# A change to a kernel

A Trainium2 kernel in Tile for eight cores. Each change is traced through the code before it is run; then its result is given, and at the end why.

## The inputs

From the reference program:

~~~python
D_MODEL = 1024
BATCH = 1
SEQ = 512
DEPTH = 1
DEC_BATCH = 1
DEC_SEQ = 1024
PAST_LEN = 128
HEAD_DIM = 64
N_HEADS = D_MODEL // HEAD_DIM
A_HEADS = N_HEADS // 2
A_KV_HEADS = 2
A_GROUP = A_HEADS // A_KV_HEADS
A_RADIUS = 128
B_HEADS = N_HEADS - A_HEADS
B_DILATIONS = ((128, 1), (512, 4), (2048, 16))
A_WIDTH = A_HEADS * HEAD_DIM
A_KV_WIDTH = A_KV_HEADS * HEAD_DIM
B_WIDTH = B_HEADS * HEAD_DIM
MIX_WIDTH = A_WIDTH + B_WIDTH
IN_WIDTH = A_WIDTH + 2 * A_KV_WIDTH + 3 * B_WIDTH
N_EXPERTS = 16
N_GROUPS = 4
EXPERTS_PER_GROUP = N_EXPERTS // N_GROUPS
TOP_K = 2
D_EXPERT = 256
D_SHARED = 256
DEEPNORM_ALPHA = (2 * DEPTH) ** 0.25
DEEPNORM_BETA = (8 * DEPTH) ** -0.25
LN_EPS = 1e-5
RMS_EPS = 1e-6
kernel_name = "hybrid_bidir_window_dilated_moe_encoder"
_drawn_inputs = setup_float32
def setup_float32(seed: int = 0) -> dict:
    key = jax.random.key(0)
    ks = jax.random.split(key, 22)
    nrm = jax.random.normal
    f32 = jnp.float32
    col_scale = jnp.concatenate([
        jnp.ones((A_WIDTH + A_KV_WIDTH,), f32),
        jnp.full((A_KV_WIDTH,), DEEPNORM_BETA, f32),
        jnp.ones((2 * B_WIDTH,), f32),
        jnp.full((B_WIDTH,), DEEPNORM_BETA, f32)])
    return {
        "x_prompt": nrm(ks[0], (BATCH, SEQ, D_MODEL), f32),
        "x_sample": nrm(ks[1], (DEC_BATCH, DEC_SEQ, D_MODEL), f32),
        "w_in": nrm(ks[2], (DEPTH, D_MODEL, IN_WIDTH), f32) * D_MODEL ** -0.5 * col_scale,
        "sink_a": nrm(ks[3], (DEPTH, A_HEADS), f32),
        "norm_a": 1.0 + 0.02 * nrm(ks[4], (DEPTH, A_WIDTH), f32),
        "norm_b": 1.0 + 0.02 * nrm(ks[5], (DEPTH, B_WIDTH), f32),
        "w_out": nrm(ks[6], (DEPTH, MIX_WIDTH, D_MODEL), f32) * MIX_WIDTH ** -0.5 * DEEPNORM_BETA,
        "ln1_g": 1.0 + 0.02 * nrm(ks[7], (DEPTH, D_MODEL), f32),
        "ln1_b": 0.02 * nrm(ks[8], (DEPTH, D_MODEL), f32),
        "w_router": nrm(ks[9], (D_MODEL, N_EXPERTS), f32) * D_MODEL ** -0.5,
        "router_bias": 0.01 * nrm(ks[10], (N_EXPERTS,), f32),
        "w_gate": nrm(ks[11], (DEPTH, N_EXPERTS, D_MODEL, D_EXPERT), f32) * D_MODEL ** -0.5,
        "w_up": nrm(ks[12], (DEPTH, N_EXPERTS, D_MODEL, D_EXPERT), f32) * D_MODEL ** -0.5,
        "w_down": nrm(ks[13], (DEPTH, N_EXPERTS, D_EXPERT, D_MODEL), f32) * D_EXPERT ** -0.5 * DEEPNORM_BETA,
        "ws_gate": nrm(ks[14], (DEPTH, D_MODEL, D_SHARED), f32) * D_MODEL ** -0.5,
        "ws_up": nrm(ks[15], (DEPTH, D_MODEL, D_SHARED), f32) * D_MODEL ** -0.5,
        "ws_down": nrm(ks[16], (DEPTH, D_SHARED, D_MODEL), f32) * D_SHARED ** -0.5 * DEEPNORM_BETA,
        "ln2_g": 1.0 + 0.02 * nrm(ks[17], (DEPTH, D_MODEL), f32),
        "ln2_b": 0.02 * nrm(ks[18], (DEPTH, D_MODEL), f32),
    }
def setup_float32(seed=0):
    import zlib
    import numpy as np
    out = dict(_drawn_inputs(seed))
    spreads = {}
    factors = {}
    for name, (base, spread) in spreads.items():
        noise = np.random.default_rng([zlib.crc32(name.encode()), seed]).standard_normal(out[name].shape)
        drawn = base * np.exp(spread * noise) if base else spread * noise
        out[name] = __import__('jax').numpy.asarray(drawn.astype(out[name].dtype))
    for name, factor in factors.items():
        out[name] = (out[name] * factor).astype(out[name].dtype)
    return out
def setup_inputs():
    return {k: jnp.asarray(v).astype(jnp.bfloat16) for k, v in setup_float32(0).items()}
~~~

## The kernel

This version passes the check below. Parts that the changes do not touch are left out, as marked.

~~~python
import contextlib
import ml_dtypes
import numpy as np
import concourse.bass as bass
from concourse import mybir
from concourse.replica_groups import get_cc_xor_peer_info
BF = mybir.dt.bfloat16
F32 = mybir.dt.float32
OP = mybir.AluOpType
AF = mybir.ActivationFunctionType
AX = mybir.AxisListType
ALL = ("core_a", "core_b", "hbm")
CAP = 48
ALPHA = 2.0 ** 0.25
GROUPS = [list(range(8))]
STREAM = {False: {}, True: {"stream": "slow"}}
TOK = ((0, 128), (1, 64))
# ... lines 18 to 35 left out
        for kb in range(2):
# ... lines 37 to 70 left out
def kernel(tc, ins, outs):
    nc = tc.nc
    pid = nc.partition_id()
    V, A, P, T = nc.vector, nc.scalar, nc.gpsimd, nc.tensor
# ... lines 75 to 79 left out
    def attention_true_max(cp, mixT, qT, kv, vk, V1, sink, ident):
        with tc.psum_pool(name="tmp", bufs=2) as pp, tc.sbuf_pool(name="tms", bufs=2, side="right") as sb:
# ... lines 82 to 87 left out
            for hd in range(2):
                part = slice(64 * hd, 64 * hd + 64)
                keys = kv if hd == 0 else vk
                vals = slice(0, 64) if hd == 0 else slice(128, 192)
                bias = sb.tile([128, 1920], F32, name="bias", bufs=1)
                nc.sync.dma_start(out=bias[:], in_=ds_d[1 + hd])
                V.scalar_tensor_tensor(out=bias[:], in0=dist[:], scalar=slope[:, hd:hd + 1], in1=bias[:], op0=OP.mult, op1=OP.add)
                for seq in range(2):
                    base, L = 512 * seq, 512 * (seq + 1)
                    for qb in range(L // 128):
                        sm = sb.tile([128, 1024], F32, name="sm")
                        for c in range(0, L, 512):
                            ps = pp.tile([128, 512], F32, name="ps")
# ... lines 101 to 125 left out
    def body(slow, bad):
        A.preload_act_table_set("natural_log_exp_and_others")
        with tc.sbuf_pool(name="const", bufs=1) as cp:
# ... lines 129 to 136 left out
            xoT = cp.tile([128, 8, 192], BF, name="xoT")
# ... lines 138 to 156 left out
            g1T = cp.tile([128, 2, 8], BF, name="g1T")
# ... lines 158 to 165 left out
            ident = cb[:, 0:128]
            bd = cb[:, 128:256]
            ut = cb[:, 256:384]
# ... lines 169 to 172 left out
            ndiag = cf[:, 16:32].rearrange("p (i j) -> p i j", i=4)
# ... lines 174 to 184 left out
            lnp = cp.tile([128, 4, 1024], BF, name="lnp")
            for i, nm in enumerate(["ln1_g", "ln1_b", "ln2_g", "ln2_b"]):
                held.append(lambda i=i, nm=nm: nc.sync.dma_start(out=lnp[:, i, :], in_=ins[nm][0, :].partition_broadcast(128)))
            lnq = cp.tile([128, 4, 512], BF, name="lnq")
# ... lines 189 to 191 left out
            wsg = cp.tile([128, 8, 256], BF, name="wsg")
            wsu = cp.tile([128, 8, 256], BF, name="wsu")
            wsd = cp.tile([128, 2, 1024], BF, name="wsd")
            held.append(lambda: nc.sync.dma_start(out=wsg[:], in_=ins["ws_gate"][0].rearrange("(t p) f -> p t f", p=128)))
            held.append(lambda: nc.sync.dma_start(out=wsu[:], in_=ins["ws_up"][0].rearrange("(t p) f -> p t f", p=128)))
            held.append(lambda: nc.sync.dma_start(out=wsd[:], in_=ins["ws_down"][0].rearrange("(t p) f -> p t f", p=128)))
            wg = cp.tile([128, 2, 8, 256], BF, name="wg")
            wu = cp.tile([128, 2, 8, 256], BF, name="wu")
            wd = cp.tile([128, 2, 2, 1024], BF, name="wd")
            nrmf = cp.tile([128, 8], F32, name="nrmf")
            P.tensor_scalar(out=nrmf[:], in0=nrm[:], scalar1=1.0 / ALPHA, scalar2=None, op0=OP.mult)
# ... lines 203 to 210 stand in the diff
            V.memset(lzero[:], 0.0)
            lsink = cp.tile([128, 128], BF, name="lsink")
            V.memset(lsink[:], 0.0)
            V.tensor_copy(out=lsink[0:1, 64:128], in_=esink[0:1, :].to_broadcast([1, 64]))
            V.tensor_tensor(out=lsink[32:33, 64:128], in0=esink[32:33, :].to_broadcast([1, 64]), in1=lsink[0:1, 64:128], op=OP.subtract)
# ... lines 216 to 224 stand in the diff
            wl = cp.tile([128, 2, 16], BF, name="wl")
            wlr = cp.tile([128, 8, 32], BF, name="wlr")
            wlr2 = cp.tile([128, 8, 32], BF, name="wlr2")
            def a2a(dst, src, pat, kind="rearrange"):
                with tc.collective(replica_groups=GROUPS, shared_outs=[dst], sems=1, **STREAM[slow]) as cc:
                    (recv,) = cc.sems
                    inc = cc.remote_dma_broadcast_einops(dst, src, remote_sem=recv, **{kind: pat})
                    cc.wait_inc(recv, inc, acquire=[dst])
            def a2a_pieces(steps, dst, pat):
                with tc.collective(replica_groups=GROUPS, shared_outs=dst, sems=len(steps), **STREAM[slow]) as cc:
                    sent = []
                    for recv, step in zip(cc.sems, steps):
                        to, src = step()
                        sent.append((recv, cc.remote_dma_broadcast_einops(to, src, remote_sem=recv, rearrange=pat), to))
                    for recv, inc, to in sent:
                        cc.wait_inc(recv, inc, acquire=[to])
            def gather(cc, recv, dst, src, stores):
                for arm in tc.SwitchCoreId([mybir.EngineType.Pool, mybir.EngineType.SP], n=256):
                    rank = arm.logical % 8
                    if rank == 0:
                        cc.wait_entry_barrier(synchronizes=[dst])
                        total = 0
                        for r in range(1, 8):
                            total += bin(get_cc_xor_peer_info(arm.logical + r, r, node_id_4=arm.node_id_4).peer_dma_mask).count("1")
                        cc.wait_inc(recv, total, acquire=[dst])
                        for o, x in stores:
                            nc.sync.dma_start(out=o, in_=x)
                    else:
                        to = get_cc_xor_peer_info(arm.logical, rank, node_id_4=arm.node_id_4)
                        cc.remote_dma(dst[:, rank - 1:rank], src, remote_sem=recv, pid=to.peer_pid,
                                      routing_id=to.peer_routing_id, dma_engine_mask=to.peer_dma_mask)
            def transposes(dst, full, packed, ti):
                if ti == 0:
                    for t in range(8):
                        T.transpose(dst[:, t], full[:, t * 128:t * 128 + 128], ident)
                    return [(slice(4 * k, 4 * k + 4), dst[:, 4 * k:4 * k + 4]) for k in range(2)]
                for t in range(4):
                    T.transpose(dst[:, 2 * t:2 * t + 2].rearrange("p a n -> p (a n)"), packed[:, t * 128:t * 128 + 128], ident)
                return [(slice(4 * k, 4 * k + 4), dst[:].rearrange("p (t k) n -> p k t n", k=2)[:, k]) for k in range(2)]
            last_pv = []
            def keep_warm(pool, n, tag, after):
                w = pool.tile([128, 512], F32, name="warm", tag=tag)
                with tc.issue_after(after.ins):
                    for _ in range(n):
                        T.matmul(w[:], lzero[:], ones[:], start=True, stop=True)
            def hold(dma, ins):
                tc.add_manual_dep(dma.ins, ins.ins.name, mybir.DependencyInfo(mybir.DependencyClass.Sync, mybir.DependencyReason.DATA), reason="after the exchange")
# ... lines 272 to 288 left out
            with tc.psum_pool(name="pj", bufs=2) as pj, tc.psum_pool(name="sp", bufs=3) as sp, \
# ... lines 290 to 295 left out
                for g in range(2):
                    ps = pj.tile([128, 192], F32, name="kvp", tag="pj")
# ... lines 298 to 305 left out
                def project(ch):
                    c = slice(ch * 512, ch * 512 + 512)
                    for g, dst in ((0, qT), (1, vk)):
                        ps = pj.tile([128, 512], F32, name="proj", tag="pj")
# ... lines 310 to 351 left out
                def head_b(seq):
# ... lines 353 to 378 left out
                    else:
                        ps = []
# ... lines 381 to 416 left out
                got_kv = P.tensor_copy(out=kv[:, 0:512].rearrange("p (j c) -> p j c", c=8), in_=kvr[:, :, 128:192].rearrange("p c j -> p j c"))
# ... lines 418 to 420 left out
                vtrans(V4[:, 4:12, 64:128], key4(vk, 1), lo_)
                vtrans(V1[:, 4:12, 128:192], [vk[:, i * 128:i * 128 + 128] for i in range(4, 12)], lo_)
                woT = ap.tile([128, 8, 128], BF, name="woT")
                pst = pj.tile([128, 8, 128], BF, name="wot", tag="pj")
# ... lines 425 to 441 stand in the diff
                    hold(load(), arrived)
                if not slow:
                    head_b(1)
                vtrans(V1[:, :, 0:64], [kv[:, i * 128:i * 128 + 128] for i in range(12)], hi_)
                if not slow:
# ... lines 447 to 453 stand in the diff
            gsum = cp.tile([128, 2], F32, name="gsum")
            V.tensor_reduce(out=gsum[:, 0:1], in_=guard[:], axis=AX.X, op=OP.add)
# ... lines 456 to 461 stand in the diff
                sc = mp.tile([128, 2, 16], F32, name="sc")
                def halves_of(z, ti):
                    return [z[:, 0], z[:, 1]] if ti == 0 else [z[:]]
                def moments(parts, mv):
                    st = mp.tile([128, 2, 6], F32, name="st", bufs=2)
                    for h, part in enumerate(parts):
                        V.bn_stats(out=st[:, h], in_=part)
                    if len(parts) == 1:
                        P.tensor_copy(out=st[0:64, 1], in_=st[64:128, 0])
                        V.tensor_copy(out=st[64:128, 1], in_=st[0:64, 0])
                    V.bn_aggr(out=mv, in_=st[:])
# ... lines 473 to 494 stand in the diff
                sq = mp.tile([128, 8, 192], BF, name="sq")
                mxn = mp.tile([128, 8, 192], BF, name="mxn")
                rstd = mp.tile([128, 192], F32, name="rstd")
                bi = mp.tile([128, 2, 16], F32, name="bi")
                mask = mp.tile([128, 2, 16], BF, name="mask")
                gates = mp.tile([128, 2, 16], F32, name="gates")
                pm1 = mp.tile([128, 2, 16], BF, name="pm1")
                S = mp.tile([128, 2, 2, 8, CAP], BF, name="S")
# ... lines 503 to 513 left out
                def swiglu(out, pg, pu, shape, scale=None):
                    t = mp.tile([128] + shape, BF, name="sw%d" % shape[-1], bufs=2)
                    silus.append(A.activation(out=t[:], in_=pg, func=AF.Silu))
                    if scale is None:
                        V.tensor_tensor(out=out, in0=t[:], in1=pu, op=OP.mult)
                    else:
                        V.scalar_tensor_tensor(out=out, in0=t[:], scalar=scale, in1=pu, op0=OP.mult, op1=OP.mult)
# ... lines 521 to 562 stand in the diff
                            T.matmul(zps[0][:, h], l, wo[:, r, h * 512:h * 512 + 512], start=False, stop=(r == 7), skip_group_check=True)
                        T.matmul(lg[0], l, wlr2[:, r], start=False, stop=(r == 7), skip_group_check=True)
                    for r in range(8):
# ... lines 566 to 585 stand in the diff
                    def rank_parts(src, n, nm, eng):
                        cmp = mp.tile([128, n, 4, 4], BF, name="cmp" + nm)
                        eq = mp.tile([128, n, 4, 4], BF, name="eq" + nm)
                        bj = src.unsqueeze(2).to_broadcast([128, n, 4, 4])
                        bi_ = src.unsqueeze(3).to_broadcast([128, n, 4, 4])
                        V.tensor_tensor(out=eq[:], in0=bj, in1=bi_, op=OP.is_equal)
                        eng.tensor_tensor(out=eq[:], in0=eq[:], in1=tri.unsqueeze(1).to_broadcast([128, n, 4, 4]), op=OP.mult)
                        V.tensor_tensor(out=cmp[:], in0=bj, in1=bi_, op=OP.is_gt)
                        return cmp, eq
                    def rank_finish(cmp, eq, n, nm):
                        rk = mp.tile([128, n, 4], F32, name="rk" + nm)
                        V.tensor_tensor(out=cmp[:], in0=cmp[:], in1=eq[:], op=OP.add)
                        V.tensor_reduce(out=rk[:], in_=cmp[:], axis=AX.X, op=OP.add)
# ... lines 599 to 609 stand in the diff
                    gsel = mp.tile([128, 8], F32, name="gsel")
                    V.tensor_scalar(out=gsel[:], in0=rkg[:].rearrange("p t g -> p (t g)"), scalar1=0.5, scalar2=None, op0=OP.is_lt)
                    V.scalar_tensor_tensor(out=mask[:].rearrange("p t (g i) -> p (t g) i", i=4), in0=rk[:], scalar=1.5,
                                           in1=gsel[:].unsqueeze(2).to_broadcast([128, 8, 4]), op0=OP.is_lt, op1=OP.mult)
# ... lines 614 to 624 stand in the diff
                    V.tensor_tensor(out=gv[:], in0=sc[:], in1=mask[:], op=OP.mult)
                    V.tensor_reduce(out=gden[:], in_=gv[:], axis=AX.X, op=OP.add)
                    V.reciprocal(out=gden[:], in_=gden[:])
                    V.scalar_tensor_tensor(out=gates[:], in0=gv[:], scalar=1.0 / ALPHA, in1=gden[:].unsqueeze(2).to_broadcast([128, 2, 16]), op0=OP.mult, op1=OP.mult)
                def count_bad(pool):
                    V.tensor_reduce(out=badv[:, 0:1], in_=pm1[:].rearrange("p t e -> p (t e)"), axis=AX.X, op=OP.max)
                    V.tensor_scalar(out=badv[:, 1:2], in0=badv[:, 0:1], scalar1=CAP + 0.5, scalar2=None, op0=OP.is_gt)
                    V.tensor_tensor(out=badv[:, 2:3], in0=badv[:, 1:2], in1=gsum[:, 1:2], op=OP.subtract)
                    V.tensor_scalar(out=badb[:], in0=badv[:, 2:3], scalar1=1.0, scalar2=None, op0=OP.add)
                    badp = pool.tile([128, 1], F32, name="badp", bufs=1)
                    T.matmul(badp[:], ones[:, 0:128], badb[:], start=True, stop=True)
                    V.tensor_copy(out=badc[:], in_=badp[:].to_broadcast([128, 2]))
                G = mp.tile([128, 8, 192], BF, name="G")
                h = mp.tile([128, 2, 2, 8, 64], BF, name="h")
                P.memset(h[:], 0.0)
                Ys = mp.tile([128, 8, 1024], BF, name="Ys")
                Yr = mp.tile([128, 8, 1024], BF, name="Yr")
# ... lines 642 to 657 stand in the diff
                    o1, o0 = outs[1][0].rearrange("(p r) d -> p r d", p=128), outs[0][0].rearrange("(p r) d -> p r d", p=64)
# ... lines 659 to 666 stand in the diff
                                nc.sync.dma_start(out=o, in_=x)
                        return
# ... lines 669 to 686 stand in the diff
                    XS = [qp.tile([128, 8, 8 * CAP + 2 * e], BF, name="XS%d" % e) for e in range(2)]
                    XR = [qp.tile([128, 8, 8 * CAP + 2 * e], BF, name="XR%d" % e) for e in range(2)]
                    def slot_view(X):
                        return X[:, :, 0:8 * CAP].rearrange("p s (t c) -> p s t c", c=CAP)
                    with tc.psum_pool(name="dp", bufs=4) as dp:
                        def dispatch(e):
                            if rd + e:
                                build_s(e, rd)
# ... lines 695 to 706 stand in the diff
                                P.tensor_copy(out=XS[1][:, :, 8 * CAP:8 * CAP + 2], in_=badc[:].unsqueeze(1).to_broadcast([128, 8, 2]))
# ... lines 708 to 728 stand in the diff
                            for ft in range(2):
                                pg = ep2.tile([128, 8, CAP], F32, name="pg")
                                pu = ep2.tile([128, 8, CAP], F32, name="pu")
                                for t in range(8):
                                    T.matmul(pg[:], wg[:, e, t, ft * 128:ft * 128 + 128], xr[:, :, t, :], start=(t == 0), stop=(t == 7))
                                for t in range(8):
                                    T.matmul(pu[:], wu[:, e, t, ft * 128:ft * 128 + 128], xr[:, :, t, :], start=(t == 0), stop=(t == 7))
                                swiglu(h[:, e, ft, :, 0:CAP], pg[:], pu[:], [8, CAP])
                    if not slow:
                        badf = mp.tile([128, 1], F32, name="badf")
# ... lines 739 to 751 stand in the diff
                                py = yp.tile([128, 512], F32, name="py")
                                for e in range(2):
                                    for ft in range(2):
                                        T.matmul(py[e * 64:e * 64 + 64, 0:m], h[:, e, ft, s], wd[:, e, ft, pc], start=(ft == 0), stop=(ft == 1))
                                if s % 2:
                                    V.tensor_copy(out=Ys[:, s, pc], in_=py[:, 0:m])
                                else:
                                    A.copy(out=Ys[:, s, pc], in_=py[:, 0:m])
                            return Yr[:, :, pc], Ys[:, :, pc]
                        a2a_pieces([lambda pc=pc: experts_down(pc) for pc in PIECES], [Yr[:]], "R p S d -> S p R d")
                        if rd == 0:
                            for hf in range(2):
                                hsl = slice(hf * 512, hf * 512 + 512)
                                T.matmul(zc[hf][:], ident, x1b[:, hsl], start=True, stop=False, skip_group_check=True)
                                for ft in range(2):
                                    T.matmul(zc[hf][:], hs[:, ft, 0:128], wsd[:, ft, hsl], start=False, stop=False, skip_group_check=True)
                            T.matmul(zc[2][:], ident, x1p[:], start=True, stop=False, skip_group_check=True)
                            for ft in range(2):
                                both_halves(zc[2], hs[:, ft, 128:192], wsd[:, ft, 0:512], wsd[:, ft, 512:1024], False, False)
# ... lines 771 to 777 stand in the diff
                                else:
# ... lines 779 to 784 stand in the diff
        unsafe = nc.values_load(bad[0:1, 0:1], min_val=0, max_val=4096)
        with tc.If(unsafe > 0):
            body(True, bad)
~~~

## The check

Each version is built for the chip and then run in the instruction-level simulator with its race detector on. The run must end, and the outputs must be finite and agree with the reference within bounds. A version can fail by a data race, a semaphore race, a deadlock, NaN or inf, wrong values, a read of memory that it has not written, or a refusal by the build. The simulator fills memory that was never written with NaN and refuses most reads of bytes that still belong to an earlier tile. Tile gives a tile its slot at its first write; tiles of one tag take their slots in the order in which the code first writes them, while other ready work may be reordered; a deadlock over slots is found when the kernel is built.

## Change 1, to the kernel above

~~~diff
--- before.py
+++ after.py
@@ -203,8 +203,8 @@
             esink = cp.tile([128, 1], F32, name="esink")
             A.activation(out=esink[:], in_=sink[:], func=AF.Exp)
             eps = cp.tile([128, 2], F32, name="eps")
+            P.memset(eps[:, 1:2], 1e-5 / ALPHA ** 2)
             P.memset(eps[:, 0:1], 1e-6)
-            P.memset(eps[:, 1:2], 1e-5 / ALPHA ** 2)
             ones = cp.tile([128, 512], BF, name="ones")
             V.memset(ones[:], 1.0)
             lzero = cp.tile([128, 128], BF, name="lzero")
@@ -216,9 +216,12 @@
             rw32 = cp.tile([128, 2, 8, 16], F32, name="rw32")
             for i in range(2):
                 P.tensor_tensor(out=rw32[:, i], in0=wr[:], in1=g1T[:, i].unsqueeze(2).to_broadcast([128, 8, 16]), op=OP.mult)
-            rw = cp.tile([128, 2, 2, 8, 16], BF, name="rw")
-            P.tensor_copy(out=rw[:, 0], in_=rw32[:])
-            P.tensor_tensor(out=rw[:, 1], in0=rw32[:], in1=rw[:, 0], op=OP.subtract)
+            rwu = cp.tile([128, 2, 2, 8, 16], BF, name="rwu")
+            P.tensor_copy(out=rwu[:, 0], in_=rw32[:])
+            P.tensor_tensor(out=rwu[:, 1], in0=rw32[:], in1=rwu[:, 0], op=OP.subtract)
+            rw = cp.tile([128, 2, 8, 16], BF, name="rw")
+            g1f = cp.tile([128, 2, 8], F32, name="g1f")
+            P.tensor_copy(out=g1f[:], in_=g1T[:])
             mixT = cp.tile([128, 8, 192], BF, name="mixT")
             mx = cp.tile([128, 8, 192], BF, name="mx")
             cs = cp.tile([128, 2, 16], F32, name="cs")
@@ -425,17 +428,20 @@
                 for t in range(8):
                     T.transpose(pst[:, t], wor[:, t * 128:t * 128 + 128], ident)
                 V.tensor_copy(out=woT[:], in_=pst[:])
+                pc = pj.tile([128, 2, 16], F32, name="pc", tag="pj")
+                for t in range(8):
+                    for k in range(2):
+                        T.matmul(pc[:], ones[:, 0:128], rwu[:, k, :, t], start=(t + k == 0), stop=(t + k == 8))
+                V.tensor_copy(out=cs[:], in_=pc[:])
+                V.scalar_tensor_tensor(out=rw32[:, 0], in0=cs[:, 0].unsqueeze(1).to_broadcast([128, 8, 16]), scalar=-1.0 / 1024, in1=rw32[:, 0], op0=OP.mult, op1=OP.add)
+                V.tensor_copy(out=rw[:, 0], in_=rw32[:, 0])
+                V.tensor_tensor(out=rw[:, 1], in0=rw32[:, 0], in1=rw[:, 0], op=OP.subtract)
                 pw = pj.tile([128, 16], F32, name="pw", tag="pj")
                 for t in range(8):
                     for k in range(2):
-                        T.matmul(pw[:], woT[:, t], rw[:, k, 0, t], start=(t + k == 0), stop=(t + k == 8))
+                        T.matmul(pw[:], woT[:, t], rw[:, k, t], start=(t + k == 0), stop=(t + k == 8))
                 V.tensor_copy(out=wl[:, 0], in_=pw[:])
                 V.tensor_tensor(out=wl[:, 1], in0=pw[:], in1=wl[:, 0], op=OP.subtract)
-                pc = pj.tile([128, 2, 16], F32, name="pc", tag="pj")
-                for t in range(8):
-                    for k in range(2):
-                        T.matmul(pc[:], ones[:, 0:128], rw[:, k, :, t], start=(t + k == 0), stop=(t + k == 8))
-                V.tensor_copy(out=cs[:], in_=pc[:])
                 a2a(wlr[:], wl[:].rearrange("p a e -> p (a e)"), "R p c -> S p R c", "repeat")
                 arrived = P.tensor_copy(out=wlr2[:], in_=wlr[:])
                 for load in held[2:]:
@@ -447,7 +453,7 @@
                     head_a(0)
                 if not slow:
                     head_a(1)
-                    keep_warm(pj, 12, "pj", last_pv[-1])
+                    keep_warm(pj, 4, "pj", last_pv[-1])
             if slow:
                 attention_true_max(cp, mixT, qT, kv, vk, V1, sink, ident)
             att_stack.close()
@@ -456,6 +462,8 @@
             V.tensor_scalar(out=gsum[:, 1:2], in0=gsum[:, 0:1], scalar1=1e13, scalar2=None, op0=OP.is_lt)
             a2a(mx[:], mixT[:], "R p S t -> S p R t")
             with tc.sbuf_pool(name="moe", bufs=1) as mp:
+                zn0 = mp.tile([128, 1024], BF, name="zn0")
+                zn1 = mp.tile([128, 512], BF, name="zn1")
                 x1b = mp.tile([128, 1024], BF, name="x1b")
                 x1p = mp.tile([128, 512], BF, name="x1p")
                 x1T = mp.tile([128, 8, 192], BF, name="x1T")
@@ -473,22 +481,24 @@
                 def rsqrt_of(mv, rs, nm):
                     A.activation(out=rs, in_=mv[:, :, 1], func=AF.Ln, bias=eps[:, 1:2])
                     A.activation(out=rs, in_=rs, func=AF.Exp, scale=-0.5)
-                    P.tensor_tensor(out=nm, in0=mv[:, :, 0], in1=rs, op=OP.mult)
-                    P.tensor_scalar(out=nm, in0=nm, scalar1=-1.0, scalar2=None, op0=OP.mult)
-                def stats(parts):
+                    V.scalar_tensor_tensor(out=nm, in0=mv[:, :, 0], scalar=-1.0, in1=rs, op0=OP.mult, op1=OP.mult)
+                def weigh(zn, prm, g, b, out, hs_, eng):
+                    eng.tensor_tensor(out=out[:, hs_], in0=zn[:, hs_], in1=prm[:, g, hs_], op=OP.mult)
+                    eng.tensor_tensor(out=out[:, hs_], in0=out[:, hs_], in1=prm[:, b, hs_], op=OP.add)
+                def layer_norm2(parts, out):
                     mv = mp.tile([128, 1, 2], F32, name="mv", bufs=2)
                     rs = mp.tile([128, 2], F32, name="rs", bufs=2)
+                    zn = mp.tile([128, 1024], BF, name="zn", bufs=2)
                     moments(parts, mv[:, 0])
                     rsqrt_of(mv, rs[:, 0:1], rs[:, 1:2])
-                    return rs[:, 0:1], rs[:, 1:2]
-                def normalise(parts, rs, nm, g, b, out, eng):
-                    zn = mp.tile([128, 1024], BF, name="zn", bufs=2)
-                    prm = lnp if len(parts) == 2 else lnq
                     for h, part in enumerate(parts):
                         hs_ = slice(h * 512, h * 512 + 512)
-                        A.activation(out=zn[:, hs_], in_=part, func=AF.Identity, scale=rs, bias=nm)
-                        eng.tensor_tensor(out=zn[:, hs_], in0=zn[:, hs_], in1=prm[:, g, hs_], op=OP.mult)
-                        eng.tensor_tensor(out=out[:, hs_], in0=zn[:, hs_], in1=prm[:, b, hs_], op=OP.add)
+                        if h == 0:
+                            V.tensor_scalar(out=zn[:, hs_], in0=part, scalar1=mv[:, 0, 0:1], scalar2=rs[:, 0:1], op0=OP.subtract, op1=OP.mult)
+                        else:
+                            A.activation(out=zn[:, hs_], in_=part, func=AF.Identity, scale=rs[:, 0:1], bias=rs[:, 1:2])
+                        weigh(zn, lnp if len(parts) == 2 else lnq, 2, 3, out, hs_, V)
+                        yield hs_
                 def both_halves(z, lhsT, rhs0, rhs1, start, stop):
                     T.matmul(z[0:64], lhsT, rhs0, start=start, stop=stop, skip_group_check=True)
                     return T.matmul(z[64:128], lhsT, rhs1, start=start, stop=stop, skip_group_check=True)
@@ -521,42 +531,45 @@
                 hs = mp.tile([128, 2, 192], BF, name="hs")
                 def shared_expert(pool, after):
                     for ti, n in TOK:
-                        xtp = pool.tile([128, 8, n], BF, name="xtp", tag="tr", bufs=1)
-                        for t, part in transposes(xtp, x1b, x1p, ti):
-                            A.copy(out=x1T[:, t, ti * 128:ti * 128 + n], in_=part)
+                        xtp = pool.tile([128, 8, n], BF, name="xtp", tag="z%d" % ti)
+                        for slabs, part in transposes(xtp, zn0, zn1, ti):
+                            for i, t in enumerate(range(slabs.start, slabs.stop)):
+                                A.activation(out=x1T[:, t, ti * 128:ti * 128 + n], in_=part[:, i], func=AF.Identity, scale=g1f[:, 0, t:t + 1], bias=g1f[:, 1, t:t + 1])
                     for ft in range(2):
-                        pgu = pool.tile([128, 2, 192], F32, name="pgu", tag="sh", bufs=2)
-                        for k, w in enumerate((wsg, wsu)):
-                            for t in range(8):
-                                T.matmul(pgu[:, k], w[:, t, ft * 128:ft * 128 + 128], x1T[:, t], start=(t == 0), stop=(t == 7))
-                        with tc.issue_after(after.ins):
-                            swiglu(hs[:, ft], pgu[:, 0], pgu[:, 1], [192], 1.0 / ALPHA)
+                        pgu = pool.tile([128, 2, 192], F32, name="pgu", tag=("z2", "z0")[ft])
+                        with contextlib.ExitStack() as order:
+                            if ft:
+                                order.enter_context(tc.issue_after(after.ins))
+                            for k, w in enumerate((wsg, wsu)):
+                                for t in range(8):
+                                    T.matmul(pgu[:, k], w[:, t, ft * 128:ft * 128 + 128], x1T[:, t], start=(t == 0), stop=(t == 7))
+                        swiglu(hs[:, ft], pgu[:, 0], pgu[:, 1], [192], 1.0 / ALPHA)
                 shared_pool = contextlib.ExitStack()
                 shp = shared_pool.enter_context(tc.psum_pool(name="shp", bufs=1))
                 with tc.psum_pool(name="zp", bufs=1) as zp:
                     zps = [zp.tile([128, 2, 512], F32, name="zps0"), zp.tile([128, 512], F32, name="zps1")]
                     lgt = zp.tile([128, 2, 2, 16], F32, name="lgt")
                     lg = [lgt[:, i] for i in range(2)]
-                    first = V.tensor_tensor(out=sq[:, 0:4], in0=mx[:, 0:4], in1=mx[:, 0:4], op=OP.mult)
+                    first = V.tensor_tensor(out=sq[:, 0:5], in0=mx[:, 0:5], in1=mx[:, 0:5], op=OP.mult)
                     for e in range(2):
                         for w, src, pat in ((wg, "w_gate", "(t p) f -> p t f"), (wu, "w_up", "(t p) f -> p t f"), (wd, "w_down", "(t p) f -> p t f")):
                             hold(nc.sync.dma_start(out=w[:, e], in_=ins[src][0, e].rearrange(pat, p=128)), first)
-                    A.activation(out=sq[:, 4:8], in_=mx[:, 4:8], func=AF.Square)
-                    ms = zp.tile([128, 512], F32, name="ms", tag="ms")
-                    for r in range(8):
-                        last_ms = T.matmul(ms[:, 0:192], bd, sq[:, r], start=(r == 0), stop=(r == 7))
+                    A.activation(out=sq[:, 5:8], in_=mx[:, 5:8], func=AF.Square)
                     for h in range(2):
                         T.matmul(zps[0][:, h], ident, x0[:, h * 512:h * 512 + 512], start=True, stop=False, skip_group_check=True)
                     T.matmul(zps[1][:], ident, x0p[:], start=True, stop=False, skip_group_check=True)
                     T.matmul(lgt[:].rearrange("p t k e -> p (t k e)"), lzero[:], ones[:, 0:64], start=True, stop=False, skip_group_check=True)
                     for t in range(8):
-                        T.matmul(lg[0], xoT[:, t, 0:128], rw[:, :, 0, t], start=False, stop=False, skip_group_check=True)
-                        both_halves(lg[1], xoT[:, t, 128:192], rw[:, :, 0, t], rw[:, :, 0, t], False, False)
+                        T.matmul(lg[0], xoT[:, t, 0:128], rw[:, :, t], start=False, stop=False, skip_group_check=True)
+                        both_halves(lg[1], xoT[:, t, 128:192], rw[:, :, t], rw[:, :, t], False, False)
+                    ms = zp.tile([128, 512], F32, name="ms", tag="ms")
+                    for r in range(8):
+                        last_ms = T.matmul(ms[:, 0:192], bd, sq[:, r], start=(r == 0), stop=(r == 7))
                     A.activation(out=rstd[:], in_=ms[:, 0:192], func=AF.Ln, bias=eps[:, 0:1])
                     A.activation(out=rstd[:], in_=rstd[:], func=AF.Exp, scale=-0.5)
                     for r in range(8):
                         V.scalar_tensor_tensor(out=mxn[:, r], in0=mx[:, r], scalar=nrmf[:, r:r + 1], in1=rstd[:], op0=OP.mult, op1=OP.mult)
-                    keep_warm(shp, 6, "tr", last_ms)
+                    keep_warm(shp, 5, "z0", last_ms)
                     for r in range(8):
                         l = mxn[:, r, 0:128]
                         for h in range(2):
@@ -566,20 +579,20 @@
                         l = mxn[:, r, 128:192]
                         both_halves(zps[1], l, wo[:, r, 0:512], wo[:, r, 512:1024], False, r == 7)
                         last_z = both_halves(lg[1], l, wlr2[:, r], wlr2[:, r], False, r == 7)
-                    keep_warm(shp, 12, "tr", last_z)
+                    keep_warm(shp, 12, "z0", last_z)
                     mv = mp.tile([128, 2, 2], F32, name="mv1")
                     rs = mp.tile([128, 2, 2], F32, name="rs1")
                     for ti in range(2):
                         moments(halves_of(zps[ti], ti), mv[:, ti])
                     rsqrt_of(mv, rs[:, 0], rs[:, 1])
                     l1 = mp.tile([128, 2, 16], F32, name="l1")
-                    l2 = mp.tile([128, 2, 16], F32, name="l2")
                     V.tensor_reduce(out=l1[:], in_=lgt[:].rearrange("p t k e -> p t e k"), axis=AX.X, op=OP.add)
-                    V.tensor_tensor(out=l2[:], in0=mv[:, :, 0:1].to_broadcast([128, 2, 16]), in1=cs[:, 0].unsqueeze(1).to_broadcast([128, 2, 16]), op=OP.mult)
-                    V.tensor_tensor(out=l1[:], in0=l1[:], in1=l2[:], op=OP.subtract)
                     V.tensor_tensor(out=l1[:], in0=l1[:], in1=rs[:, 0].unsqueeze(2).to_broadcast([128, 2, 16]), op=OP.mult)
                     V.tensor_tensor(out=l1[:], in0=l1[:], in1=cs[:, 1].unsqueeze(1).to_broadcast([128, 2, 16]), op=OP.add)
                     sig = A.activation(out=sc[:], in_=l1[:], func=AF.Exp, scale=-1.0)
+                    for h in range(2):
+                        A.activation(out=zn0[:, h * 512:h * 512 + 512], in_=zps[0][:, h], func=AF.Identity, scale=rs[:, 0, 0:1], bias=rs[:, 1, 0:1])
+                    A.activation(out=zn1[:], in_=zps[1][:], func=AF.Identity, scale=rs[:, 0, 1:2], bias=rs[:, 1, 1:2])
                     V.tensor_scalar(out=sc[:], in0=sc[:], scalar1=1.0, scalar2=None, op0=OP.add)
                     V.reciprocal(out=sc[:], in_=sc[:])
                     V.tensor_tensor(out=bi[:], in0=sc[:], in1=rb[:].unsqueeze(1).to_broadcast([128, 2, 16]), op=OP.add)
@@ -599,11 +612,11 @@
                         return rk
                     b8 = bi[:].rearrange("p t (g i) -> p (t g) i", i=4)
                     pr = mp.tile([128, 8, 4, 4], F32, name="pr")
-                    V.tensor_tensor(out=pr[:], in0=b8.unsqueeze(2).to_broadcast([128, 8, 4, 4]), in1=b8.unsqueeze(3).to_broadcast([128, 8, 4, 4]), op=OP.add)
-                    V.tensor_tensor(out=pr[:], in0=pr[:], in1=ndiag.unsqueeze(1).to_broadcast([128, 8, 4, 4]), op=OP.add)
+                    P.tensor_tensor(out=pr[:], in0=b8.unsqueeze(2).to_broadcast([128, 8, 4, 4]), in1=b8.unsqueeze(3).to_broadcast([128, 8, 4, 4]), op=OP.add)
+                    P.tensor_tensor(out=pr[:], in0=pr[:], in1=ndiag.unsqueeze(1).to_broadcast([128, 8, 4, 4]), op=OP.add)
                     gs = mp.tile([128, 2, 4], F32, name="gs")
                     V.tensor_reduce(out=gs[:].rearrange("p t g -> p (t g)"), in_=pr[:], axis=AX.XY, op=OP.max)
-                    cmp, eq = rank_parts(b8, 8, "a", V)
+                    cmp, eq = rank_parts(b8, 8, "a", P)
                     cmpg, eqg = rank_parts(gs[:], 2, "g", V)
                     rk = rank_finish(cmp, eq, 8, "a")
                     rkg = rank_finish(cmpg, eqg, 2, "g")
@@ -614,11 +627,13 @@
                     pos = zp.tile([128, 2, 16], F32, name="pos", tag="ms")
                     T.matmul(pos[:, 0], ut, mask[:, 0], start=True, stop=True)
                     T.matmul(pos[:, 1], ones[:, 0:128], mask[:, 0], start=True, stop=False, skip_group_check=True)
-                    both_halves(pos[:, 1], ut[0:64, 0:64], mask[0:64, 1], mask[0:64, 1], False, True)
+                    last_pos = both_halves(pos[:, 1], ut[0:64, 0:64], mask[0:64, 1], mask[0:64, 1], False, True)
                     V.scalar_tensor_tensor(out=pm1[:], in0=pos[:], scalar=1.0, in1=mask[:], op0=OP.add, op1=OP.mult)
                     build_s(0, 0)
-                    for ti in range(2):
-                        normalise(halves_of(zps[ti], ti), rs[:, 0, ti:ti + 1], rs[:, 1, ti:ti + 1], 0, 1, (x1b, x1p)[ti], (P, V)[ti])
+                    shared_expert(shp, last_pos)
+                    for h in range(2):
+                        weigh(zn0, lnp, 0, 1, x1b, slice(512 * h, 512 * h + 512), P)
+                    weigh(zn1, lnq, 0, 1, x1p, slice(0, 512), P)
                 gv = mp.tile([128, 2, 16], F32, name="gv")
                 gden = mp.tile([128, 2], F32, name="gden")
                 def make_gates():
@@ -642,16 +657,13 @@
                 fin = mp.tile([128, 1024], BF, name="fin")
                 finp = mp.tile([128, 512], BF, name="finp")
                 PIECES = (slice(0, 512), slice(512, 768), slice(768, 1024))
-                def combine(z, start):
-                    for pc in PIECES:
-                        hf, c = pc.start // 512, slice(pc.start % 512, pc.start % 512 + pc.stop - pc.start)
+                def combine(z, start, i):
+                    for c in [slice(0, 512)] if i == 0 else [slice(0, 256), slice(256, 512)]:
                         for r in range(8):
-                            T.matmul(z[hf][:, c], G[:, r, 0:128], Yr[:, r, pc], start=(start and r == 0), stop=(r == 7), skip_group_check=True)
-                    for k in range(2):
-                        for pc in PIECES[k:1 + 2 * k]:
-                            c = slice(pc.start % 512, pc.start % 512 + pc.stop - pc.start)
-                            for r in range(8):
-                                T.matmul(z[2][64 * k:64 * k + 64, c], G[:, r, 128:192], Yr[:, r, pc], start=(start and r == 0), stop=(r == 7), skip_group_check=True)
+                            for k in range(2) if i == 2 else [i]:
+                                rows = slice(64 * k, 64 * k + 64) if i == 2 else slice(0, 128)
+                                T.matmul(z[i][rows, c], G[:, r, 128:192] if i == 2 else G[:, r, 0:128], Yr[:, r, 512 * k + c.start:512 * k + c.stop],
+                                         start=(start and r == 0), stop=(r == 7), skip_group_check=True)
                 def halves(ap, x):
                     return [(ap[:, :, 512 * k:512 * k + 512], x[64 * k:64 * k + 64]) for k in range(2)]
                 def output(z, fq):
@@ -659,8 +671,8 @@
                     if slow:
                         for ti in range(2):
                             f = (fin, finp)[ti]
-                            parts = [z[0][:], z[1][:]] if ti == 0 else [z[2][:]]
-                            normalise(parts, *stats(parts), 2, 3, f, V)
+                            for _ in layer_norm2([z[0][:], z[1][:]] if ti == 0 else [z[2][:]], f):
+                                pass
                             full = fq.tile([128, 8, 1024 - 512 * ti], BF, name="full%d" % ti)
                             a2a(full[:], f[:], "R p d -> S p R d", "repeat")
                             for o, x in ([(o1, full[:])] if ti == 0 else halves(o0, full)):
@@ -669,18 +681,15 @@
                     FS = fq.tile([128, 7, 1024], BF, name="FS")
                     FP = fq.tile([128, 7, 512], BF, name="FP")
                     with tc.collective(replica_groups=GROUPS, shared_outs=[FS[:], FP[:]], sems=3) as cc:
-                        combine(z, False)
-                        for ti in range(2):
-                            parts = [z[0][:], z[1][:]] if ti == 0 else [z[2][:]]
-                            normalise(parts, *stats(parts), 2, 3, (fin, finp)[ti], V)
-                            if ti == 0:
-                                for k in range(2):
-                                    c = slice(512 * k, 512 * k + 512)
-                                    own = fin[:, c].unsqueeze(1)
-                                    gather(cc, cc.sems[k], FS[:, :, c], own, [(o1[:, 0:1, c], own), (o1[:, 1:8, c], FS[:, :, c])])
-                            else:
-                                own = finp[:].unsqueeze(1)
-                                gather(cc, cc.sems[2], FP[:], own, halves(o0[:, 0:1], own) + halves(o0[:, 1:8], FP[:]))
+                        combine(z, False, 0)
+                        combine(z, False, 2)
+                        combine(z, False, 1)
+                        for _ in layer_norm2([z[2][:]], finp):
+                            own = finp[:].unsqueeze(1)
+                            gather(cc, cc.sems[2], FP[:], own, halves(o0[:, 0:1], own) + halves(o0[:, 1:8], FP[:]))
+                        for k, c in enumerate(layer_norm2([z[0][:], z[1][:]], fin)):
+                            own = fin[:, c].unsqueeze(1)
+                            gather(cc, cc.sems[k], FS[:, :, c], own, [(o1[:, 0:1, c], own), (o1[:, 1:8, c], FS[:, :, c])])
                 for rd in range(4 if slow else 1):
                     mid = contextlib.ExitStack()
                     qp = mid.enter_context(tc.sbuf_pool(name="mid", bufs=1, side="right"))
@@ -695,12 +704,12 @@
                             for t in range(4):
                                 ps = [dp.tile([128, 8, CAP], F32, name="disp") for _ in range(2)]
                                 for k in range(2):
-                                    T.matmul(ps[k][:], x1b[:, (t + 4 * k) * 128:(t + 4 * k) * 128 + 128], S[:, e, 0], start=True, stop=False)
+                                    T.matmul(ps[k][:], zn0[:, (t + 4 * k) * 128:(t + 4 * k) * 128 + 128], S[:, e, 0], start=True, stop=False)
                                 for k in range(2):
                                     part = slice(64 * k, 64 * k + 64)
-                                    T.matmul(ps[k][:], x1p[part, t * 128:t * 128 + 128], S[part, e, 1], start=False, stop=True)
-                                A.copy(out=slot_view(XS[e])[:, :, t, :], in_=ps[0][:])
-                                V.tensor_copy(out=slot_view(XS[e])[:, :, t + 4, :], in_=ps[1][:])
+                                    T.matmul(ps[k][:], zn1[part, t * 128:t * 128 + 128], S[part, e, 1], start=False, stop=True)
+                                A.activation(out=slot_view(XS[e])[:, :, t, :], in_=ps[0][:], func=AF.Identity, scale=g1f[:, 0, t:t + 1], bias=g1f[:, 1, t:t + 1])
+                                V.tensor_scalar(out=slot_view(XS[e])[:, :, t + 4, :], in0=ps[1][:], scalar1=g1f[:, 0, t + 4:t + 5], scalar2=g1f[:, 1, t + 4:t + 5], op0=OP.mult, op1=OP.add)
                             if e == 1:
                                 if rd == 0:
                                     count_bad(dp)
@@ -708,21 +717,19 @@
                             return XR[e][:], XS[e][:]
                         a2a_pieces([lambda e=e: dispatch(e) for e in range(2)], [XR[e][:] for e in range(2)], "R p S c -> S p R c")
                         if rd == 0:
-                            shared_expert(shp, sig)
-                    if rd == 0:
-                        make_gates()
-                    Sg = qp.tile([128, 2, 8, 2, 64], BF, name="Sg")
-                    P.memset(Sg[:], 0.0)
-                    for e in range(2):
-                        for ti in range(2):
-                            V.tensor_tensor(
-                                out=Sg[:, ti, :, e, 0:CAP], in0=S[:, e, ti],
-                                in1=gates[:, ti].rearrange("p (s e) -> p s e", e=2)[:, :, e:e + 1].to_broadcast([128, 8, CAP]), op=OP.mult)
-                    for ti, n in TOK:
-                        gt = shp.tile([128, 8, n], BF, name="gt", tag="tr", bufs=1)
-                        for r in range(8):
-                            T.transpose(gt[:, r], Sg[0:n, ti, r].rearrange("p e c -> p (e c)"), ident[0:n, 0:n])
-                        V.tensor_copy(out=G[:, :, ti * 128:ti * 128 + n], in_=gt[:])
+                            make_gates()
+                        Sg = qp.tile([128, 2, 8, 2, 64], BF, name="Sg")
+                        P.memset(Sg[:], 0.0)
+                        for e in range(2):
+                            for ti in range(2):
+                                V.tensor_tensor(
+                                    out=Sg[:, ti, :, e, 0:CAP], in0=S[:, e, ti],
+                                    in1=gates[:, ti].rearrange("p (s e) -> p s e", e=2)[:, :, e:e + 1].to_broadcast([128, 8, CAP]), op=OP.mult)
+                        for ti, n in TOK:
+                            gt = dp.tile([128, 8, n], BF, name="gt", bufs=1)
+                            for r in range(8):
+                                T.transpose(gt[:, r], Sg[0:n, ti, r].rearrange("p e c -> p (e c)"), ident[0:n, 0:n])
+                            V.tensor_copy(out=G[:, :, ti * 128:ti * 128 + n], in_=gt[:])
                     with tc.psum_pool(name="ep2", bufs=2) as ep2:
                         for e in range(2):
                             xr = slot_view(XR[e])
@@ -739,13 +746,11 @@
                         V.tensor_reduce(out=badf[:], in_=XR[1][:, :, 8 * CAP:8 * CAP + 1].rearrange("p s o -> p (s o)"), axis=AX.X, op=OP.add)
                         V.tensor_copy(out=bad[:], in_=badf[:])
                     mid.close()
-                    if rd == (3 if slow else 0):
-                        shared_pool.close()
-                    with tc.psum_pool(name="yp", bufs=2 if slow else 4) as yp, tc.psum_pool(name="cpz", bufs=1) as cz, \
+                    with tc.psum_pool(name="yp", bufs=2 if slow else 4) as yp, \
                             tc.sbuf_pool(name="fin", bufs=1, side="right") as fq:
                         with tc.issue_after(silus[-1].ins):
                             A.preload_act_table_set("natural_log_exp_and_others")
-                        zc = [cz.tile([128, 512], F32, name="zc%d" % i) for i in range(3)]
+                        zc = [shp.tile([128, 512], F32, name="zc%d" % i, tag="z%d" % ((i + 1) % 3)) for i in range(3)]
                         def experts_down(pc):
                             m = pc.stop - pc.start
                             for s in range(8):
@@ -771,7 +776,8 @@
                         if not slow:
                             output(zc, fq)
                         else:
-                            combine(zc, rd > 0)
+                            for i in range(3):
+                                combine(zc, rd > 0, i)
                             for i in range(3):
                                 if rd == 0:
                                     V.tensor_copy(out=zacc[i][:], in_=zc[i][:])
@@ -779,6 +785,7 @@
                                     V.tensor_tensor(out=zacc[i][:], in0=zacc[i][:], in1=zc[i][:], op=OP.add)
                             if rd == 3:
                                 output(zacc, fq)
+                shared_pool.close()
     with tc.sbuf_pool(name="flag", bufs=1) as flp:
         bad = flp.tile([128, 1], mybir.dt.int32, name="bad")
         body(False, bad)
~~~

### Trace

**Step 1. Hunks in order.**
- eps: the two Pool memsets swap places; columns 0 and 1 are disjoint.
- rw: the old split becomes `rwu`; the new `rw` is [128,2,8,16] BF; `g1f` is an F32 copy of `g1T`.
- pj block: `pc` moves before `pw`, `rw32[:, 0]` is centred, `rw` is written there, and `pw` reads `rw[:, k, t]`. keep_warm drops from 12 to 4.
- moe pool: `zn0` (2048 B) and `zn1` (1024 B) are added.
- layer norm: `weigh` and the generator `layer_norm2` replace `stats` and `normalise`.
- shared_expert: tags z0, z1 and z2 of `shp` replace tr and sh; input is zn0/zn1 with scale and bias on ScalarE.
- zp block: square split is 5/3, `ms` comes later, `lg` uses the new rw, `l2` goes.
- router: `pr` and one `eq` product move to Pool.
- after pos: shared_expert, then `weigh` into x1b/x1p.
- combine/output: one accumulator at a time; prompt piece first, with sems[2].
- dispatch: zn0/zn1 are dispatched and the affine is applied on evacuation.
- make_gates, Sg and gt move inside the `dp` pool; gt leaves shp tag tr.
- end: `cz` goes, zc takes shp tags, and shared_pool closes after the round loop.

**Step 2. Are the centred router weights the same function?** `pc` accumulates ones against `rwu[:, k, :, t]`, start at t+k=0 and stop at t=7,k=1, giving column sums on every partition: cs[:,0]=Σ g·W and cs[:,1]=Σ b·W. `rw32[:, 0]` loses cs/1024, so z·rw equals (z−mean)·gW and the removed `l2` term is absorbed. `rw[:, 0]` and `rw[:, 1]` are written by VectorE before `pw` and before `lg`. In `lg`, `rw[:, :, t]` is [128,2,16], matching `lgt[:, i]`. The Pool write of rw32 precedes the VectorE write in the trace, so Tile orders it. Both `pc` and `pw` use tag pj, two slots, first written in code order and released by their VectorE copies. The values agree.

**Step 3. Is everything read written, and legal for its engine?** `g1f` comes from `g1T`, filled in left-out lines and already read by rw32. Scalars `g1f[:, 0, t:t+1]` are [128,1] F32, both the same dtype, as the Trainium skill's VectorE scalar-operands page asks of two pointer scalars. The Pool operands added (among them b8, ndiag, eq, tri, zn0, zn1, lnq) are SBUF tiles, so the rule that GpSimd cannot touch PSUM is kept. `rsqrt_of` with a VectorE product reads `mv` and `rs` in SBUF.

**Step 4. Does dispatching zn instead of x1 change values?** A filled slot gets g·zn+b, which is x1. An empty slot gets b rather than 0. In combine its weight is `Sg` = S·gates = 0 for an empty slot, so the finite expert output is multiplied by zero. `h` columns 48 to 63 stay at the memset. The routed sum is unchanged. The flag columns 384 and 385 are outside `slot_view`, so they are untouched by the bias.

**Step 5. Can the z0/z1/z2 tags deadlock?** `shp` has bufs=1, and z0 is first written by warm (5), warm (12), xtp of ti=0, pgu of ft=1, then zc[2]. xtp of ti=0 is released by eight ScalarE activations, pgu by `swiglu`. z2: pgu of ft=0, then zc[1]. z1: xtp of ti=1, then zc[0]. The `issue_after` edge for ft=1 points to last_pos, an earlier PE instruction that depends on mask and not on pgu. No cycle appears. In slow rounds zc repeats per round, released by the zacc operations.

**Step 6. Does PSUM still fit at each pool?** A bank is 2 KiB per partition and there are 8.

With zp open: zps0 is 2×512×4 = 4096 B, two banks; zps1 one; lgt 256 B padded to one; `ms` and `pos` share tag ms, one. zp = 5. shp: z0, z1 and z2, each at most 2048 B (xtp 8×128×2 = 2048, zc 512×4 = 2048), = 3. Sum 8.

With dp open, before the change: "disp" is 8×48×4 = 1536 B, one bank, `bufs=4`, so 4; `badp` has `bufs=1`, one more; shp had tr (1) and sh (2). Sum 8, exactly full.

After the change: shp is still 3, since all three tags occur. dp still opens with `tc.psum_pool(name="dp", bufs=4)`, a line outside every hunk, and "disp" keeps 4. `count_bad(dp)` still makes `badp` in dp, 1. Now `gt = dp.tile([128, 8, n], BF, name="gt", bufs=1)` sits in the same pool with no tag. Its default tag is its own name, so it shares no slot with disp or badp. Its size is 8×128×2 = 2048 B, one bank. dp = 4+1+1 = 6, and 6+3 = 9 banks.

**Step 7. Does anything recover the ninth bank?** zp closes before dp opens, which frees 5 banks. shp cannot shrink: `shared_pool.close()` now stands after the round loop, and zc needs z0, z1 and z2 later. Slots belong to a tag for the pool's life, so badp's release does not hand its bank to gt. `badp` is made only in round 0 of each body, and body(False) has exactly that round. So the 9 banks are needed in the fast body. The demand is 18 KiB per partition against 16 KiB.

**Step 8. The later pools.** ep2: pg and pu with bufs=2 is 4, plus shp 3 = 7. yp: 4 plus shp 3 = 7; in slow 2+3 = 5. Only dp exceeds.

**Step 9. Output order.** combine covers z[0] in one 512 slice, z[2] and z[1] in 256 slices; for i=1, Yr columns run 512 to 768, then 768 to 1024; for z[2], k picks rows 0 to 63 or 64 to 127. All r from 0 to 7 are added once, stop at r=7. Generator order: sems[2] with FP, then k=0 and k=1 with sems[0] and [1]; each semaphore serves one gather. The slices yielded are 0:512 and 512:1024, written by `weigh` before `gather` reads fin. Nothing is wrong here.

**Step 10. SBUF.** Growth is about 3 KiB in moe and a little over 0.5 KiB in const for rwu, rw and g1f; the total cannot be formed from the printed lines.

**Step 11. Weighing.** The arithmetic, operands, tags and collectives close. The one finding is the dp pool: 4 disp + 1 badp + 1 gt beside three live shp banks is nine of eight. It does not depend on schedule and is met while the kernel is being built, before any simulated instruction. The forecast is a refusal for lack of PSUM space; the remaining doubt is whether the builder sizes the pool by tags as its description says.

Verdict before the run: the build refuses it (chance of passing: 10 in 100).

### Result

The version was refused by the build.

~~~text
ValueError: Not enough space for pool "dp" with 12 kb per partition, max_allocated=0 in MemoryType.PSUM. There was 5 banks left
Pool allocated at kernel.py:809
~~~

## Trying a fix

Step 6 of the trace found this. The 12 kb are dp's six banks, four for "disp", one for `badp`, one for the new `gt`; the 5 banks left are eight less the three of `shp`. Giving `gt` the "disp" tag removes the sixth without reducing any tag's slots.

~~~diff
--- before.py
+++ after.py
@@ -727,5 +727,5 @@
                                     in1=gates[:, ti].rearrange("p (s e) -> p s e", e=2)[:, :, e:e + 1].to_broadcast([128, 8, CAP]), op=OP.mult)
                         for ti, n in TOK:
-                            gt = dp.tile([128, 8, n], BF, name="gt", bufs=1)
+                            gt = dp.tile([128, 8, n], BF, name="gt", tag="disp")
                             for r in range(8):
                                 T.transpose(gt[:, r], Sg[0:n, ti, r].rearrange("p e c -> p (e c)"), ident[0:n, 0:n])
~~~

A "disp" slot grows from 1536 to 2048 bytes and remains one bank, so dp needs 4 + 1 = 5 banks. Both `gt` tiles come after the sixteen dispatch tiles, whose evacuations do not depend on `gt`, so slot reuse makes no cycle. The later pools need at most seven banks with `shp`. What remains is the unprinted SBUF total and any fault that the build refusal hid. Chance of passing: 86 in 100.

The patched version passed the check.

The pass confirms that five banks suffice for `dp` and that the refusal hid no fault that the check finds; the patched version was not run on a chip. The patch cures the fault and keeps the change's move of `gt` into `dp`. It gives up `gt`'s own slot: each `gt` tile now waits for a "disp" slot to be evacuated. Three slots for "disp" would also fit by count, at the cost of one dispatch buffer.

## Why change 1 failed

The rule that decides the case comes from Tile's description: tiles of one tag share `bufs` slots sized to the largest of them, a PSUM slot is padded to a bank, and a tile without a tag takes its name as its tag. The refusal bears out that the slots of all tags are added, whatever the lifetimes of the tiles. Before the change, `gt` used tag "tr" of `shp`, a bank that it shared with `xtp` and the warm tile.

On a chip. The build refuses this version, so no program exists and nothing reaches a chip.

The trace in hindsight. The trace's forecast was right, and step 6 decided it. Step 7 properly saw that releasing `badp` lends `gt` nothing under another tag.

Step 2 has a slip: "released by their VectorE copies". That holds for `pc`; `pw` is read again after its copy by the subtract that writes `wl[:, 1]`, which is its last reader.

Step 4's zero weight for empty slots rests on the unprinted `build_s`, and step 3's `tri` on left-out lines. The refusal settles step 11's doubt over sizing by tag. The pass of the patched version, which shares the other lines, agrees with steps 5, 8 and 9 and shows that the SBUF total left open in step 10 fits.

To carry over. When a tile moves into another PSUM pool, add up that pool's tags times `bufs` in banks with every pool open beside it. An untagged tile whose name no other tile's tag shares costs `bufs` slots of its own, each at least a bank, even when its lifetime never meets another's.
